# Two conditioned layers: forgetting attention, then a state-space mixer, with MLPs

A Trainium2 kernel in raw Bass, and a series of changes to it. Each change is traced through the code, then its result is given.

The kernel multiplies in high and low halves: `UH`/`UL` hold activations, `WH`/`WL` hold weight panels, and each panel sums three products into one of two PSUM slots, `pp(0)` (banks 0 and 1) or `pp(1)` (banks 2 and 3). `pp_full` counts finished slot uses and `pp_free` counts emptied ones; the printed waits are written against a start of 2 for `pp_free`. The GpSimd engine splits weights and makes the `ada` modulation sums, while the scalar and vector engines empty PSUM and do softmax, norms and scans. In `fox`, nine rounds overlap the projection panels of one head pair with the attention of the pair before it, in 18 turns per round. `ssm` overlaps panels and scan in the same way, and SBUF offsets are shared by buffers of different phases, so semaphores and each engine's program order keep their lifetimes apart.

## The kernel

This version passes the check below. Parts that the changes do not touch are left out, as marked.

~~~python
import numpy as np
import concourse.bass as bass
from concourse import mybir
F32 = mybir.dt.float32
F32R = mybir.dt.float32r
ALU = mybir.AluOpType
ACT = mybir.ActivationFunctionType
AX = mybir.AxisListType
ds = bass.ds
P128 = 128
D = 1024
S = 1024
KT = D // P128
HALF = 512
FF = 4 * D
HEADS, DH = 16, 64
PAIRS = HEADS // 2
QB = S // P128
DI = 2 * D
GROUPS = 8
NSTATE = 128
HPG = 4
DT0 = DI + DI + 2 * GROUPS * NSTATE
MASKED = -(2.0 ** 100)
EPS = 1e-5
ALPHA = (2.0 * 2) ** 0.25
P_FOX = 1
P_WO = P_FOX + 3 * PAIRS
P_MLP0 = P_WO + KT
P_DT = P_MLP0 + 64
P_SSM = P_DT + 1
P_OUT = P_SSM + 6 * GROUPS
P_MLP1 = P_OUT + 2 * KT
P_END = P_MLP1 + 64
U_F = 8
U_FOX = U_F + 1
U_WO = U_FOX + 4 * PAIRS
U_OF_P = U_WO - P_WO
U_END = P_END + U_OF_P
ADA_JOBS = 80
class Count:
    def __init__(self, sem):
        self.sem, self.base, self.k = sem, 0, 0
    @property
    def n(self):
        return self.base + self.k
    def at(self, base):
        self.base, self.k = base, 0
    def inc(self, ins):
        ins.then_inc(self.sem, 1)
        self.k += 1
def rounds(eng, work):
    work(0, 0, True, False)
    work(1, 1, True, True)
    with eng.Fori(0, 3) as r:
        work(2 * r + 2, 0, True, True)
        work(2 * r + 3, 1, True, True)
    work(8, 0, False, True)
def build(nc, x, c, ada_w, ada_b, ln_mix_g, ln_mix_b, ln_mlp_g, ln_mlp_b, mlp_w1, mlp_w2,
# ... lines 60 to 63 left out
    def place(name, shape, dt, off):
        return nc.alloc_sbuf_tensor_at(name, shape, dt, offset=off)
    def keep(name, shape, dt=F32):
        off = top[0]
        top[0] += (int(np.prod(shape[1:])) * 4 + 31) // 32 * 32
        return place(name, shape, dt, off)
    UH, UL = keep("UH", [128, KT, S], F32R), keep("UL", [128, KT, S], F32R)
    RAW = keep("RAW", [128, 2, KT, 128])
    WH, WL = keep("WH", [128, 2, KT, 128], F32R), keep("WL", [128, 2, KT, 128], F32R)
    ADARAW, ADAACC = keep("ADARAW", [128, KT, 128]), keep("ADAACC", [128, 2, 128])
    IDF, IDR = keep("IDF", [128, 128]), keep("IDR", [128, 128], F32R)
    ONESF = keep("ONESF", [128, 128])
    MASKA = keep("MASKA", [128, 128], F32R)
    ONES2 = keep("ONES2", [128, 128], F32R)
    VEC1, VEC2, VEC3 = keep("VEC1", [128, 104]), keep("VEC2", [128, 112]), keep("VEC3", [128, 128])
    MOD = keep("MOD", [128, 96])
    COND = keep("COND", [128, 16])
    COLS = keep("COLS", [128, 4, 4, 8])
    G1 = keep("G1", [128, 4, 8])
    CBH = keep("CBH", [128, 32])
    DCOL = keep("DCOL", [128, 16])
    DALL = keep("DALL", [128, 32])
    SMALL = keep("SMALL", [128, 16])
    NEGM, RSUM, RINV = keep("NEGM", [128, 8]), keep("RSUM", [128, 8]), keep("RINV", [128, 8])
    OSUM = keep("OSUM", [64, 256])
    W0 = top[0]
    K = 1024
    def at(name, shape, kb, dt=F32):
        return place(name, shape, dt, W0 + int(kb * K))
    HH, HL = at("HH", [128, KT, S], 0, F32R), at("HL", [128, KT, S], 32, F32R)
    Y0, Y1 = at("Y0", [128, KT, S], 0), at("Y1", [128, KT, S], 32)
    R = at("R", [128, KT, S], 64)
    TA, TB, SQ = at("TA", [128, S], 96), at("TB", [128, S], 100), at("SQ", [128, S], 104)
    LA, LB, LM = at("LA", [128, S], 0), at("LB", [128, S], 4), at("LM", [128, S], 12)
    U32 = at("U32", [128, 2, HALF], 8)
    LV, LS = at("LV", [128, S], 16), at("LS", [128, S], 20)
    XIN = at("XIN", [128, KT, D], 0)
    ADA0 = at("ADA0", [128, KT, 2 * D], 32)
    RST = at("RST", [128, 2, S], 96)
    XU = at("XU", [128, 2, S], 32)
    VIN = at("VIN", [128, 3, 128], 104)
    QH, QL = at("QH", [128, 2, S], 32, F32R), at("QL", [128, 2, S], 40, F32R)
    KH, KL = at("KH", [128, 2, S], 48, F32R), at("KL", [128, 2, S], 56, F32R)
    VV = at("VV", [128, 2, QB, 2, 2, DH], 64, F32R)
    VT = at("VT", [128, S], 80)
    PE_ = at("PEXP", [128, S], 84)
    PN = at("PN", [128, 2, S], 88)
    PT = at("PT", [128, QB, 2, 128], 96, F32R)
    NCR = at("NCR", [128, S], 104, F32R)
    FZ, FM, FE, FU = (at(n, [128, S], 84 + 4 * i) for i, n in enumerate(("FZ", "FM", "FE", "FU")))
    FL, FC = at("FL", [128, S], 100), at("FC", [128, S], 80)
    FNH, FNL = at("FNH", [128, S], 36, F32R), at("FNL", [128, S], 44, F32R)
    OST = at("OST", [128, 2, D], 24)
    XS = [at("XS0", [128, 2, S], 0), at("XS1", [128, 2, S], 48)]
    BC = [at("BC0", [128, 2, S], 8), at("BC1", [128, 2, S], 56)]
    XP = at("XP", [128, 3 + S + 1], 16)
    CT, TT = at("CT", [128, S], 20.25), at("TT", [128, S], 24.25)
    YR = at("YR", [128, 2, 2, S], 32)
    ES, MS, CS = at("ES", [128, HPG, 128], 64), at("MS", [128, HPG, 128], 66), at("CS", [128, HPG, 128], 68)
    XD, XE = at("XD", [128, 256], 70), at("XE", [128, 256], 71)
    BT = at("BT", [128, 128], 72)
    HS, HT = at("HS", [128, 256], 73), at("HT", [128, 256], 74)
    AROW = at("AROW", [128, S], 75, F32R)
    SEL = at("SEL", [128, 8, 128], 79, F32R)
    MASKS = at("MASKS", [128, HPG, 128], 83, F32R)
    TDT, TAC, TDE = (at(n, [128, QB, 32], 85 + i) for i, n in enumerate(("TDT", "TAC", "TDE")))
    SQ2, RS2 = at("SQ2", [128, S], 88), at("RS2", [128, S], 92)
    SELF, MASKF = at("SELF", [128, 8, 128], 104), at("MASKF", [128, HPG, 128], 32)
    DZ, DE, DU, DL = (at(n, [128, S], 48 + 4 * i) for i, n in enumerate(("DZ", "DE", "DU", "DL")))
    DTT, ACS, EAC, DDE = (at(n, [128, S], kb) for n, kb in (("DTT", 88), ("ACS", 92), ("EAC", 96), ("DDE", 100)))
    RWH = [at("RWH0", [128, S], 40, F32R), at("RWH1", [128, S], 64, F32R)]
    RWL = [at("RWL0", [128, S], 44, F32R), at("RWL1", [128, S], 68, F32R)]
    assert W0 + 108 * K <= nc.sbuf_usable_end, (W0, nc.sbuf_usable_end)
    XSCR = nc.dram_tensor("xscr", (2, KT, 128, S), F32).ap()
    CSCR = nc.dram_tensor("cscr", (HEADS, 2, S), F32).ap()
    ASCR = nc.dram_tensor("ascr", (4, GROUPS * HPG, S), F32).ap()
    YSCR = nc.dram_tensor("yscr", (2 * KT, 128, S), F32).ap()
    PS = nc.alloc_psum_tensor("PS", [128, 8 * HALF], F32)
    def bank(b, n=1):
        return PS[:, b * HALF:(b + n) * HALF]
    def pp(slot):
        return bank(2 * slot, 2)
    SEM = {}
    def sem(name):
        if name not in SEM:
            SEM[name] = nc.alloc_semaphore(name)
        return SEM[name]
# ... lines 151 to 157 left out
    FOXW, WOW, SSMW, SOUTW = w_pan
    W1W = [mlp_w1[i].rearrange("(k p) n -> p k n", p=128) for i in range(2)]
    W2W = [mlp_w2[i].rearrange("(k p) n -> p k n", p=128) for i in range(2)]
    ADAW = [ada_w[i].rearrange("(k p) n -> p k n", p=128) for i in range(2)]
    with nc.Block() as block:
# ... lines 163 to 226 left out
            def load_ssm(g, j):
                c0, step = ((2 * DI, 128), (2 * DI + D, 128), (DI, 256), (DI + 128, 256), (0, 256), (128, 256))[j]
                load(P_SSM + 6 * g + j, (P_SSM + j) % 2, SSMW[:, :, ds(step * g + c0, 128)])
# ... lines 230 to 242 left out
            def load_out(f, m, k):
                load(P_OUT + 8 * f + m, (P_OUT + k) % 2, SOUTW[:, 8 * f:8 * f + 8, ds(128 * m, 128)])
# ... lines 245 to 255 left out
        def _(pool):
            ch = Count(sem("pool_c"))
            def do(ins):
                ch.inc(ins)
                pool.wait_ge(ch.sem, ch.n)
# ... lines 261 to 283 left out
            def panel(P, par, U2):
                split(P, par, (U2, 8 * P + (16 - 8 * par)))
            cond = COND[:, 0:8].unsqueeze(2).broadcast_to([128, KT, 128])
            def ada(n, slot):
                pool.wait_ge(ada_in, 16 * n + 16)
                pool.wait_ge(ada_ev, n + 1)
                s = sem("ada_c")
                v = ADARAW[:]
                steps = [lambda: pool.tensor_tensor(v, v, cond, ALU.mult),
                         lambda: pool.tensor_tensor(v[:, 0:4], v[:, 0:4], v[:, 4:8], ALU.add),
                         lambda: pool.tensor_tensor(v[:, 0:2], v[:, 0:2], v[:, 2:4], ALU.add)]
                for i, f in enumerate(steps):
                    f().then_inc(s, 1)
                    pool.wait_ge(s, 3 * n + i + 1)
                pool.tensor_tensor(ADAACC[:, slot], v[:, 0], v[:, 1], ALU.add).then_inc(ada_done, 1)
# ... lines 299 to 309 left out
            def to_u(m, src):
                pool.tensor_scalar(UH[:, m], src[:, m], 1.0, 1.0, ALU.mult, ALU.mult).then_inc(sem("uhp"), 1)
            pool.wait_ge(pp_full, U_WO - 1)
            for m in range(KT):
                pool.wait_ge(sem("pv_ev"), 8 * (m + 1) + 1)
                to_u(m, Y0)
                pool.wait_ge(sem("uhp"), m + 1)
                pool.tensor_tensor(UL[:, m], Y0[:, m], UH[:, m].bitcast(F32), ALU.subtract).then_inc(sem("ulp"), 1)
            def panels(P0, P1, ada_too=False):
                with pool.Fori(0, (P1 - P0) // 2) as r:
                    for k in range(2):
                        panel(2 * r + (P0 + k), (P0 + k) % 2, 2 * r + (P0 - 2 + k + U_OF_P + 1))
                        if ada_too:
                            ada(2 * r + (P0 - 1 + k), (P0 - 1 + k) % 2)
            def low(n):
                for h in range(2):
                    v = slice(h * HALF, (h + 1) * HALF)
                    for k in range(KT):
                        pool.wait_ge(sem("uh"), 8 + 16 * n + 8 * h + k + 1)
                        pool.tensor_tensor(UL[:, k, v], U32[:, k % 2], UH[:, k, v].bitcast(F32), ALU.subtract).then_inc(sem("ul"), 1)
            panels(27, P_MLP0 + 2, True)
            low(0)
# ... lines 332 to 337 left out
            def do2(ins):
                ch2.inc(ins)
                pool.wait_ge(ch2.sem, ch2.n)
# ... lines 341 to 353 left out
            panel(P_OUT + 1, (P_OUT + 1) % 2, P_OUT - 1 + U_OF_P + 1)
            for m in range(KT):
                pool.wait_ge(sem(f"y0_in{m}"), 16)
                to_u(m, Y0)
                pool.wait_ge(sem("uhp"), KT + m + 1)
                pool.tensor_tensor(UL[:, m], Y0[:, m], UH[:, m].bitcast(F32), ALU.subtract).then_inc(sem("ulp"), 1)
            for m in range(KT):
                if m < 6:
                    P = P_OUT + 2 + m
                    panel(P, P % 2, P - 2 + U_OF_P + 1)
                pool.wait_ge(sem(f"y1_in{m}"), 16)
                pool.wait_ge(sem("ulp"), 2 * KT)
                pool.tensor_scalar(HH[:, m], Y1[:, m], 1.0, 1.0, ALU.mult, ALU.mult).then_inc(sem("hhp"), 1)
                pool.wait_ge(sem("hhp"), m + 1)
                pool.tensor_tensor(HL[:, m], Y1[:, m], HH[:, m].bitcast(F32), ALU.subtract).then_inc(sem("hlp"), 1)
            panels(P_OUT + 8, P_MLP1 + 2)
            low(2)
            panels(P_MLP1 + 2, P_END)
        @block.tensor
        def _(pe):
            def panel(slot, par, xh, xl, lo=0, hi=48, wait_k=None, wait_h=None):
                P_ = pp(slot)
                if wait_h is not None:
                    for h in range(2):
                        for k in range(KT):
                            wait_h(h, k)
                            v = slice(h * HALF, (h + 1) * HALF)
                            for j, (w, m) in enumerate(((WH, xh), (WH, xl), (WL, xh))):
                                mm = pe.matmul(P_[:, v], w[:, par, k, :], m[:, k, v], start=(k == 0 and j == 0),
                                               stop=(k == KT - 1 and j == 2))
                    return mm
                for n in range(lo, hi):
                    k, j = divmod(n, 6)
                    if j == 0 and wait_k is not None:
                        wait_k(k)
                    w, v, h = ((WH, xh, 0), (WH, xh, 1), (WH, xl, 0), (WH, xl, 1), (WL, xh, 0), (WL, xh, 1))[j]
                    mm = pe.matmul(P_[:, h * HALF:(h + 1) * HALF], w[:, par, k, :], v[:, k, h * HALF:(h + 1) * HALF],
                                   start=(k == 0 and j < 2), stop=(k == KT - 1 and j >= 4))
                return mm
            def begin(P, U, ahead=1):
                pe.wait_ge(w_split, P + 1)
                pe.wait_ge(pp_free, U + ahead)
            def two_panels(P, ul0):
                for k in range(2):
                    begin(P + k, P + k + U_OF_P)
                for h in range(2):
                    v = slice(h * HALF, (h + 1) * HALF)
                    for i in range(KT):
                        pe.wait_ge(sem("uh"), ul0 + 8 * h + i + 1)
                        for n, (w, m) in enumerate(((WH, UH), (WL, UH), (WH, UL))):
                            if n == 2:
                                pe.wait_ge(sem("ul"), ul0 + 8 * h + i + 1)
                            for k in range(2):
                                mm = pe.matmul(pp((P + k + U_OF_P) % 2)[:, v], w[:, (P + k) % 2, i, :], m[:, i, v],
                                               start=(i == 0 and n == 0), stop=(i == KT - 1 and n == 2))
                                if h == 1 and i == KT - 1 and n == 2:
                                    mm.then_inc(pp_full, 1)
            def ada(n, slot):
                pe.wait_ge(ada_done, n + 1)
                pe.wait_ge(ada_ev, n + 2)
                pe.matmul(bank(7)[:, 0:1], ADAACC[:, slot], ONESF[:, 0:1], start=True, stop=True).then_inc(ada_ps, 1)
# ... lines 415 to 428 left out
            for k in range(KT):
                pe.wait_ge(pp_free, k + 1)
                for t in range(QB):
                    mm = pe.transpose(pp(k % 2)[:, t * 128:(t + 1) * 128], XIN[:, t, k * 128:(k + 1) * 128], IDF[:])
                mm.then_inc(pp_full, 1)
            begin(0, U_F)
            panel(0, 0, UH, UL, wait_k=lambda k: pe.wait_ge(sem("ul"), k + 1)).then_inc(pp_full, 1)
            def fox(it, par, panels, attend):
                a = it - 1
                pb, ab = par, 1 - par
                p0 = 1 + par
                u0 = 4 * it + U_FOX
                def filler(n):
                    j, i = divmod(n, 12)
                    if not panels or i == 11:
                        return
                    lo, hi = 48 * i // 11, 48 * (i + 1) // 11
                    if i == 0:
                        begin(3 * it + (P_FOX + j), u0 + j, 2)
                    mm = panel(0, (p0 + j) % 2, UH, UL, lo, hi)
                    if hi == 48:
                        mm.then_inc(pp_full, 1)
                        ada(3 * it + j, (par + j) % 2)
                def scores(t):
# ... lines 453 to 468 left out
                def turn(t, b):
                    s, i = divmod(t, QB)
                    u = 12 * s + [0, 1, 2, 3, 4, 6, 8, 10][i] + b
                    if b == 0:
                        pe.wait_ge(sem("p"), 16 * a + (t + 2))
                        pe.wait_ge(sem("ptl"), 24 * a + (u + 1))
                    for j in range(4 * b, min(4 * b + 4, i + 1)):
                        mm = pe.transpose(bank(4 + b)[:, 128 * (j % 4):128 * (j % 4) + 128], PN[:, t % 2, 128 * j:128 * j + 128], IDF[:])
                    mm.then_inc(sem("pt"), 1)
# ... lines 478 to 499 left out
                        if 1 <= t <= 16:
                            turn(t - 1, 0)
                    filler(2 * t)
                    if attend and 1 <= t <= 16 and (t - 1) % QB >= 4:
                        turn(t - 1, 1)
                    filler(2 * t + 1)
                if panels:
                    pe.wait_ge(pp_free, u0 + (3 + 2))
                    for j in range(QB):
                        mm = pe.transpose(pp(0)[:, 128 * j:128 * j + 128], VT[:, 128 * j:128 * j + 128], IDF[:])
                    mm.then_inc(pp_full, 1)
            rounds(pe, fox)
            def stats(n):
                pe.wait_ge(sem("sqd"), 7 * (n + 1))
                for q, v in enumerate((TA, TB)):
                    for h in range(2):
                        mm = pe.matmul(bank(4 + 2 * q + h), ONESF[:], v[:, h * HALF:(h + 1) * HALF], start=True, stop=True)
                mm.then_inc(sem("stats"), 1)
            with pe.Fori(0, KT // 2) as r:
                for k in range(2):
                    P = P_WO + k
                    begin(2 * r + P, 2 * r + (P + U_OF_P), 1)
                    panel((P + U_OF_P) % 2, P % 2, UH, UL, wait_k=(lambda i: pe.wait_ge(sem("ulp"), i + 1)) if k == 0 else None).then_inc(pp_full, 1)
                    ada(2 * r + (24 + k), k % 2)
            pe.wait_ge(ada_ev, 32 + 2)
            stats(0)
            def mlp(layer, P0, ul0):
                def one(off, expr, k, xh, xl, ada_too, wait_k=None, wait_h=None):
                    P = P0 + off + k
                    begin(expr + P, expr + (P + U_OF_P), 1)
                    panel((P + U_OF_P) % 2, P % 2, xh, xl, wait_k=wait_k, wait_h=wait_h).then_inc(pp_full, 1)
                    if ada_too:
                        ada(expr + (32 + off + k), k)
# ... lines 533 to 540 left out
                def second(ada_too, f):
                    with pe.Fori(0, KT // 2) as r:
                        for k in range(2):
                            one(8, 16 * f + 2 * r, k, HH, HL, ada_too,
                                wait_k=(lambda i: pe.wait_ge(sem("hl"), 8 * f + (32 * layer + i + 3))) if k == 0 else None)
                ada_too = layer == 0
                first(ada_too, 0)
# ... lines 548 to 559 left out
            stats(1)
            two_panels(P_DT, 24)
            def ssm(it, par, panels, scan):
                g = it - 1
                xs, bc = XS[1 - par], BC[1 - par]
                SG, EB, TR, YB = bank(4), bank(5), bank(6), bank(7)
                def filler(lo, hi):
                    if not panels:
                        i = lo // 18 - 4
                        a, b = 8 * i, 8 * i + 8
                        for k in range(2):
                            a_, b_ = max(a, 48 * k), min(b, 48 * k + 48)
                            if 0 <= a_ < b_:
                                if a_ == 48 * k:
                                    begin(P_OUT + k, P_OUT + k + U_OF_P)
                                mm = panel((P_OUT + k + U_OF_P) % 2, (P_OUT + k) % 2, UH, UL, a_ - 48 * k, b_ - 48 * k,
                                           wait_k=(lambda t: pe.wait_ge(sem("ulp"), KT + t + 1)) if k == 0 else None)
                                if b_ == 48 * k + 48:
                                    mm.then_inc(pp_full, 1)
                        return
                    for j in range(0 if scan else 1, 6):
                        a, b = max(lo, 48 * j), min(hi, 48 * j + 48)
                        if a < b:
                            P = P_SSM + j
                            if a == 48 * j:
                                begin(6 * it + P, 6 * it + (P + U_OF_P), 1)
                            mm = panel((P + U_OF_P) % 2, P % 2, UH, UL, a - 48 * j, b - 48 * j)
                            if b == 48 * j + 48:
                                mm.then_inc(pp_full, 1)
                for cnk in range(QB):
                    if scan:
# ... lines 591 to 603 left out
                        mm.then_inc(sem("eb"), 1)
                        pe.wait_ge(sem("ms"), 8 * g + (cnk + 1))
                        pe.transpose(TR[:, 0:128], xs[:, 0, l], IDF[:])
                        pe.transpose(TR[:, 128:256], xs[:, 1, l], IDF[:])
                        pe.transpose(TR[:, 256:384], bc[:, 0, l], IDF[:])
                        pe.matmul(TR[:, 384:512], bc[:, 0, l], bc[:, 1, l], start=True, stop=True).then_inc(sem("tr"), 1)
                    filler(36 * cnk, 36 * cnk + 18)
                    if scan:
                        pe.wait_ge(sem("ms"), 8 * g + (cnk + 2))
                        pe.wait_ge(sem("yev"), 8 * g + (cnk + 1))
                        for h in range(HPG):
                            o, t = YB[:, 128 * h:128 * h + 128], slice(128 * (h // 2), 128 * (h // 2) + 128)
                            pe.matmul(o, XD[:, t], MS[:, h], start=True, stop=False)
                            mm = pe.matmul(o, HS[:, t], CS[:, h], start=False, stop=True)
                        mm.then_inc(sem("yps"), 1)
                        if cnk < QB - 1:
                            pe.matmul(SG[:, 0:256], BT[:], XE[:], start=True, stop=True).then_inc(sem("st"), 1)
                    filler(36 * cnk + 18, 36 * cnk + 36)
                if scan:
                    pe.wait_ge(sem("ysq"), g + 1)
                    pe.wait_ge(sem("hs"), 8 * g + 9)
                    for h in range(2):
                        mm = pe.matmul(bank(4 + h), ONESF[:], SQ2[:, h * HALF:(h + 1) * HALF], start=True, stop=True)
                    mm.then_inc(sem("rms"), 1)
# ... lines 628 to 635 left out
            for f, (xh, xl) in enumerate(((UH, UL), (HH, HL))):
                with pe.Fori(1 - f, KT // 2) as r:
                    for k in range(2):
                        P = P_OUT + 8 * f + k
                        begin(2 * r + P, 2 * r + (P + U_OF_P), 1)
                        panel((P + U_OF_P) % 2, P % 2, xh, xl,
                              wait_k=(lambda i: pe.wait_ge(sem("hlp"), i + 1)) if f == 1 and k == 0 else None).then_inc(pp_full, 1)
            stats(2)
            mlp(1, P_MLP1, 40)
            stats(3)
            for t in range(QB):
# ... lines 647 to 649 left out
                for k in range(KT):
                    mm = pe.transpose(pp((U_END + t) % 2)[:, k * 128:(k + 1) * 128], R[:, k, t * 128:(t + 1) * 128], IDF[:])
                mm.then_inc(pp_full, 1)
        def v_flat(ps):
            return ps.rearrange("p (b d) -> p b d", d=DH)
        def v_part(par, part):
            return VV[:, par].rearrange("p j s c d -> p (j s) c d")[:, :, part]
        def uses(t):
            s, i = divmod(t, QB)
            return 12 * s + [0, 1, 2, 3, 4, 6, 8, 10][i]
        EVICT = {2: 0, 3: 1, 4: 2, 6: 3, 7: 4}
        @block.scalar
        def _(act):
            own = Count(sem("act_c"))
            def link(ins):
                own.inc(ins)
                act.wait_ge(own.sem, own.n)
# ... lines 667 to 672 left out
            for k in range(KT):
                act.wait_ge(pp_full, k + 1)
                if k >= 2:
                    act.wait_ge(sem("ul"), k - 1)
                    act.wait_ge(xsp0[k % 2], 16 * (k // 2))
                ps = pp(k % 2)
                link(act.activation(XU[:, k % 2], ps, ACT.Identity, bias=MOD[:, k:k + 1], scale=COLS[:, 3, 0, k:k + 1]))
                act.activation(UH[:, k], XU[:, k % 2], ACT.Copy).then_inc(sem("uh"), 1)
                act.activation(RST[:, k % 2], ps, ACT.Copy, scale=ALPHA).then_inc(pp_free, 1)
                act.wait_ge(pp_free, k + 3)
                act.dma_start(XSCR[0, k], RST[:, k % 2]).then_inc(xsp0[k % 2], 16)
            q96 = slice(96, 128)
            def log1p_exp(n, m, e, u, l):
                act.wait_ge(sem("sp_m"), n + 1)
                act.activation(e[q96], m[q96], ACT.Exp, scale=-1.0).then_inc(sem("sp_e"), 1)
                act.wait_ge(sem("sp_u"), n + 1)
                link(act.activation(l[q96], u[q96], ACT.Ln))
                act.wait_ge(sem("sp_r"), n + 1)
                act.activation(u[q96], l[q96], ACT.Exp, scale=-1.0).then_inc(sem("sp_l"), 1)
            log1p_exp(0, FM, FE, FU, FL)
            act.wait_ge(sem("fcum"), 1)
            act.activation(FNH[q96], FC[q96], ACT.Copy).then_inc(sem("fnh"), 1)
            act.wait_ge(sem("fnh"), 1)
            act.dma_start(CSCR[:, 0, :], FNH[112:128, :].bitcast(F32)).then_inc(sem("cscr"), 16)
            act.wait_ge(sem("fnl"), 1)
            act.dma_start(CSCR[:, 1, :], FNL[112:128, :].bitcast(F32)).then_inc(sem("cscr"), 16)
            act.wait_ge(sem("cscr"), 32)
            act.wait_ge(sem("consts"), 2)
            def load_ncr(pair):
                for s in range(2):
                    src = CSCR[ds(2 * pair + s, 1)].rearrange("a b n -> (a b) n")
                    act.dma_start(NCR[64 * s:64 * s + 2, :].bitcast(F32), src).then_inc(sem("ncr_in"), 16)
            load_ncr(0)
            def fox(it, par, panels, attend):
                a = it - 1
                u0 = 4 * it + U_FOX
                def take(j):
                    act.wait_ge(pp_full, u0 + (j + 1))
                    if j == 2:
                        act.activation(VT[:], pp(0), ACT.Copy).then_inc(pp_free, 1)
                        act.wait_ge(pp_full, u0 + 4)
                        act.activation(v_part(par, 0), v_flat(pp(0)), ACT.Copy).then_inc(sem("qkvh"), 1)
                    else:
                        act.activation((QH, KH)[j][:, par], pp(0), ACT.Copy, scale=(DH ** -0.5, 1.0)[j]).then_inc(sem("qkvh"), 1)
                def hi(t, b):
                    nb = min(4, t % QB + 1 - 4 * b)
                    act.wait_ge(sem("pt"), 24 * a + (uses(t) + b + 1))
                    act.activation(PT[:, 4 * b:4 * b + nb, 0], bank(4 + b)[:, 0:128 * nb].rearrange("p (a b) -> p a b", b=128),
                                   ACT.Copy).then_inc(sem("pth"), 1)
                for t in range(18):
                    if attend:
                        if 1 <= t <= 16:
                            hi(t - 1, 0)
                        if t >= 2 and t % 2 == 1:
                            act.wait_ge(sem("pv"), 16 * a + (t - 1))
                            act.activation(OSUM[:].rearrange("p (b q) -> p b q", q=128),
                                           bank(6)[0:64].rearrange("p (b c q) -> p b c q", b=2, q=128)[:, :, 0],
                                           ACT.Copy).then_inc(sem("ocopy"), 1)
                        if t < 16:
                            n = 128 * (t % QB + 1)
                            act.wait_ge(sem("mx"), 16 * a + (t + 1))
                            act.wait_ge(sem("p"), 16 * a + (t + 1))
                            act.activation(PE_[:, 0:n], bank(2, 2)[:, 0:n], ACT.Exp, bias=NEGM[:, t % 2:t % 2 + 1],
                                           accum_out=RSUM[:, t % 2:t % 2 + 1]).then_inc(sem("exp"), 1)
                            if t == 15 and panels:
                                load_ncr(it)
                        if 1 <= t <= 16 and (t - 1) % QB >= 4:
                            hi(t - 1, 1)
                    if panels and t in (5, 11, 17):
                        take(t // 6)
            rounds(act, fox)
            def reload(n, m0=0, m1=KT):
                for m in range(m0, m1):
                    act.dma_start(R[:, m], XSCR[n, m]).then_inc(sem(f"r_in{m}"), 16)
            def squares(n, U):
                for m in range(KT):
# ... lines 749 to 756 left out
            def result(t):
                act.wait_ge(pp_full, U_END + t + 1)
                if t >= 2:
                    act.wait_ge(outd[t % 2], 16 * (t // 2))
                act.activation(OST[:, t % 2], pp((U_END + t) % 2), ACT.Copy).then_inc(pp_free, 1)
                act.wait_ge(pp_free, U_END + t + 3)
                act.dma_start(out[0, 128 * t:128 * t + 128, :], OST[:, t % 2]).then_inc(outd[t % 2], 16)
            def norm(n, to_scratch=None, last=False):
                act.wait_ge(sem("stats"), n + 1)
                for h in range(2):
                    act.activation(LS[:, h * HALF:(h + 1) * HALF], bank(4 + h), ACT.Square, scale=1.0 / D).then_inc(sem("ls"), 1)
                for h in range(2):
                    v = slice(h * HALF, (h + 1) * HALF)
                    act.wait_ge(sem("lv"), 2 * n + h + 1)
                    link(act.activation(LV[:, v], LV[:, v], ACT.Ln))
                for h in range(2):
                    v = slice(h * HALF, (h + 1) * HALF)
                    act.activation(LA[:, v], LV[:, v], ACT.Exp, scale=-0.5).then_inc(sem("la"), 1)
                for h in range(2):
                    v = slice(h * HALF, (h + 1) * HALF)
                    for k in range(KT):
                        act.wait_ge(sem("xn"), 16 * n + 8 * h + k + 1)
                        if last:
                            if h == 1 and k % 2 == 0:
                                result(k // 2)
                            act.activation(R[:, k, v], R[:, k, v], ACT.Identity, bias=VEC2[:, 56 + k:57 + k],
                                           scale=VEC2[:, 40 + k:41 + k]).then_inc(sem("rfin"), 1)
                            continue
                        e = 8 * h + k
                        act.wait_ge(sem("ul"), 8 + 16 * n + e - 1)
                        link(act.activation(U32[:, k % 2], R[:, k, v], ACT.Identity, bias=COLS[:, n, 1, k:k + 1],
                                            scale=COLS[:, n, 0, k:k + 1]))
                        act.activation(UH[:, k, v], U32[:, k % 2], ACT.Copy).then_inc(sem("uh"), 1)
                if last:
                    return
# ... lines 792 to 801 left out
            def mlp_act(layer, U0):
                c0 = own.n
                with act.Fori(0, 4) as f:
                    with act.Fori(0, KT // 2) as r:
                        own.at(c0 + 8 * f + 2 * r)
                        for k in range(2):
                            U = 16 * f + 2 * r + (U0 + k)
                            T = (TA, TB)[k]
# ... lines 810 to 820 left out
            def conv_in(it, j):
                U = 6 * it + (P_SSM + j + U_OF_P)
# ... lines 823 to 849 left out
                def take(j):
                    if j < 4:
                        if not (j == 0 and not scan):
                            conv_in(it, j)
                        act.wait_ge(sem("conv"), 4 * it + (j + 1))
                        act.activation(TT[:], CT[:], ACT.Tanh).then_inc(sem("tt"), 1)
                    else:
                        ps = pp((P_SSM + j + U_OF_P) % 2)
                        act.wait_ge(pp_full, 6 * it + (P_SSM + j + U_OF_P + 1))
                        act.wait_ge(sem("silu"), 6 * it + (j + 1))
                        act.activation(CT[:], ps, ACT.Copy, scale=0.5).then_inc(sem("zh"), 1)
                        act.activation(TT[:], ps, ACT.Tanh, scale=0.5).then_inc(pp_free, 1)
# ... lines 862 to 915 left out
        def _(dve):
            own = Count(sem("dve_c"))
            def link(ins):
                own.inc(ins)
                dve.wait_ge(own.sem, own.n)
# ... lines 921 to 925 left out
            for s in ("hs", "ms", "yev", "rms_ev", "silu"):
                dve.sem_inc(sem(s), 1)
            dve.memset(SMALL[:], 0.0).then_inc(sem("small_z"), 1)
            dve.wait_ge(sem("vec_ps"), 1)
            for n, v in enumerate((VEC1, VEC2, VEC3)):
# ... lines 931 to 948 left out
            for k in range(KT):
                dve.wait_ge(sem("uh"), k + 1)
                dve.tensor_tensor(UL[:, k], XU[:, k % 2], UH[:, k].bitcast(F32), ALU.subtract).then_inc(sem("ul"), 1)
            q96 = slice(96, 128)
            def log1p_exp(n, z, m, e, u, l):
                dve.scalar_tensor_tensor(out=m[q96], in0=z[q96], scalar=-1.0, in1=z[q96], op0=ALU.mult, op1=ALU.max).then_inc(sem("sp_m"), 1)
                dve.wait_ge(sem("sp_e"), n + 1)
                dve.tensor_scalar(u[q96], e[q96], 1.0, None, ALU.add).then_inc(sem("sp_u"), 1)
                dve.wait_ge(sem("sp_u"), n + 1)
                dve.scalar_tensor_tensor(out=m[q96], in0=u[q96], scalar=-1.0, in1=e[q96], op0=ALU.add, op1=ALU.subtract).then_inc(sem("sp_r"), 1)
                dve.wait_ge(sem("sp_l"), n + 1)
                dve.wait_ge(sem("sp_r"), n + 1)
                link(dve.tensor_tensor(m[q96], m[q96], u[q96], ALU.mult))
                link(dve.tensor_tensor(l[q96], l[q96], m[q96], ALU.subtract))
            dve.wait_ge(pp_full, U_F + 1)
            for q in xsp0:
                dve.wait_ge(q, 8 * KT)
            dve.tensor_scalar(FZ[q96], pp(0)[q96], SMALL[q96, 0:1], None, ALU.add).then_inc(pp_free, 1)
            dve.wait_ge(pp_free, U_F + 3)
            log1p_exp(0, FZ, FM, FE, FU, FL)
            link(dve.tensor_scalar(FZ[q96], FZ[q96], -1.0, 0.0, ALU.mult, ALU.max))
            link(dve.tensor_tensor(FZ[q96], FZ[q96], FL[q96], ALU.add))
            link(dve.memset(FM[q96], 1.0))
            dve.tensor_tensor_scan(FC[q96], FM[q96], FZ[q96], 0.0, ALU.mult, ALU.add).then_inc(sem("fcum"), 1)
            dve.wait_ge(sem("fnh"), 1)
            dve.tensor_tensor(FNL[q96], FC[q96], FNH[q96].bitcast(F32), ALU.subtract).then_inc(sem("fnl"), 1)
            def ada(n):
                dve.wait_ge(ada_ps, n + 1)
                dve.tensor_tensor(MOD[:, ds(n + 16, 1)], bank(7)[:, 0:1], VEC1[:, ds(n + 16, 1)], ALU.add).then_inc(ada_ev, 1)
            def fox(it, par, panels, attend):
                a = it - 1
                u0 = 4 * it + U_FOX
                def take(j):
                    dve.wait_ge(sem("qkvh"), 3 * it + (j + 1))
                    if j == 0:
                        dve.scalar_tensor_tensor(out=QL[:, par], in0=pp(0), scalar=DH ** -0.5, in1=QH[:, par].bitcast(F32),
                                                 op0=ALU.mult, op1=ALU.subtract).then_inc(pp_free, 1)
                    elif j == 1:
                        dve.tensor_tensor(KL[:, par], pp(0), KH[:, par].bitcast(F32), ALU.subtract).then_inc(pp_free, 1)
                    else:
                        dve.tensor_tensor(v_part(par, 1), v_flat(pp(0)), v_part(par, 0).bitcast(F32), ALU.subtract).then_inc(pp_free, 1)
                    ada(3 * it + j)
                def lo(t, b):
                    nb = min(4, t % QB + 1 - 4 * b)
                    dve.wait_ge(sem("pth"), 24 * a + (uses(t) + b + 1))
                    dve.tensor_tensor(PT[:, 4 * b:4 * b + nb, 1], bank(4 + b)[:, 0:128 * nb].rearrange("p (a b) -> p a b", b=128),
                                      PT[:, 4 * b:4 * b + nb, 0].bitcast(F32), ALU.subtract).then_inc(sem("ptl"), 1)
                def output(t):
                    s, i = divmod(t, QB)
                    dve.wait_ge(sem("ocopy"), 8 * a + (t // 2 + 1))
                    o = bank(6).rearrange("p (b c q) -> p b c q", b=2, q=128)
                    tmp = OSUM[0:64].rearrange("p (b q) -> p b q", q=128)
                    e = 16 * a + 2 * (t // 2)
                    dve.tensor_tensor(tmp, tmp, o[0:64, :, 1], ALU.add).then_inc(sem("osum"), 1)
                    dve.wait_ge(sem("osum"), e + 1)
                    dve.tensor_tensor(tmp, tmp, o[64:128, :, 0], ALU.add).then_inc(sem("osum"), 1)
                    dve.wait_ge(sem("osum"), e + 2)
                    dst = Y0[64 * s:64 * s + 64, ds(a, 1), 128 * (i - 1):128 * (i + 1)].rearrange("p o (b q) -> p (o b) q", q=128)
                    dve.tensor_tensor(dst, tmp, o[64:128, :, 1], ALU.add).then_inc(sem("pv_ev"), 1)
                for t in range(18):
                    if attend:
                        n = 128 * (t % QB + 1)
                        v = slice(t % 2, t % 2 + 1)
                        if t < 16:
                            dve.wait_ge(sem("sc"), 16 * a + (t + 1))
                            dve.tensor_reduce(NEGM[:, v], bank(2, 2)[:, 0:n], AX.X, ALU.max, negate=True).then_inc(sem("mx"), 1)
                        if 1 <= t <= 16:
                            lo(t - 1, 0)
                        if t >= 2 and t % 2 == 1:
                            output(t - 2)
                        if t < 16:
                            dve.wait_ge(sem("exp"), 16 * a + (t + 2))
                            dve.reciprocal(RINV[:, v], RSUM[:, v]).then_inc(sem("rinv"), 1)
                            dve.wait_ge(sem("rinv"), 16 * a + (t + 1))
                            dve.tensor_scalar(PN[:, t % 2, 0:n], PE_[:, 0:n], RINV[:, v], None, ALU.mult).then_inc(sem("p"), 1)
                        if 1 <= t <= 16 and (t - 1) % QB >= 4:
                            lo(t - 1, 1)
                    if panels and t in (5, 11, 17):
                        take(t // 6)
            rounds(dve, fox)
            def columns(n, g_at, b_at, sc_at, sh_at):
                C = COLS[:, n]
                g, b = VEC2[:, g_at:g_at + 8], VEC2[:, b_at:b_at + 8]
                link(dve.tensor_scalar(C[:, 3], MOD[:, sc_at:sc_at + 8], 1.0, None, ALU.add))
                link(dve.tensor_tensor(C[:, 0], C[:, 3], g, ALU.mult))
                link(dve.tensor_tensor(C[:, 1], C[:, 3], b, ALU.mult))
                link(dve.tensor_tensor(C[:, 1], C[:, 1], MOD[:, sh_at:sh_at + 8], ALU.add))
                link(dve.tensor_scalar(C[:, 2], g, ALPHA, None, ALU.mult))
                link(dve.tensor_scalar(C[:, 3], b, ALPHA, None, ALU.mult))
            def gate(n, at_):
                link(dve.tensor_scalar(G1[:, n], MOD[:, at_:at_ + 8], 1.0, None, ALU.add))
            def add_up(n, m, U, ada_n=None):
                dve.wait_ge(pp_full, U + 1)
                if n % 2 == 0:
                    dve.wait_ge(sem(f"r_in{m}"), 16 * (n // 2 + 1))
# ... lines 1044 to 1056 left out
            def norm(n, last=False):
# ... lines 1058 to 1074 left out
                for k in range(KT):
                    dve.wait_ge(sem("uh"), 8 + 16 * n + 8 + k + 1)
                    dve.tensor_scalar(R[:, k], R[:, k], COLS[:, n, 2, k:k + 1], COLS[:, n, 3, k:k + 1], ALU.mult, ALU.add).then_inc(sem("rp"), 1)
            dve.wait_ge(ada_ev, 24 + 2)
# ... lines 1079 to 1085 left out
            def mlp_dve(layer, U0, n):
# ... lines 1087 to 1095 left out
                with dve.Fori(0, 3) as f:
                    first(f, layer == 0)
                    with dve.Fori(0, KT // 2) as r:
                        for k in range(2):
                            U = 16 * f + 2 * r + (U0 + 8 + k)
# ... lines 1101 to 1142 left out
            def ssm(it, par, panels, scan):
# ... lines 1144 to 1146 left out
                SG, EB, TR, YB = bank(4), bank(5), bank(6), bank(7)
                def heads(v, n=128):
                    return v.rearrange("p (h n) -> p h n", n=n)
                def per_head(tab, cnk, n):
                    return tab[:, cnk, ds(4 * g, HPG)].unsqueeze(2).broadcast_to([128, HPG, n])
                def take(j):
                    if j < 4:
                        col = (it + 16, it + 24, 2 * it, 2 * it + 1)[j]
                        dve.wait_ge(sem("ct"), 4 * it + (j + 1))
                        for tap in (2, 1, 0):
                            ins = dve.scalar_tensor_tensor(out=CT[:], in0=XP[:, tap:tap + S], scalar=VEC3[:, ds(col + 32 * tap, 1)],
                                                           in1=CT[:], op0=ALU.mult, op1=ALU.add)
                            if tap:
                                ins.then_inc(sem("tap"), 1)
                                dve.wait_ge(sem("tap"), 8 * it + (2 * j + 3 - tap))
                        ins.then_inc(sem("conv"), 1)
                    if j >= 4:
                        if not (isinstance(it, int) and it == 0):
                            dve.wait_ge(sem("yout"), 32 * it)
                        dve.wait_ge(pp_free, 6 * it + (P_SSM + j + U_OF_P + 3))
                        silu(j, YR[:, par, j - 4])
# ... lines 1168 to 1235 left out
            for m in range(KT):
                U = P_OUT + m + U_OF_P
# ... lines 1238 to 1247 left out
_INPUTS = ["x", "c", "ada_w", "ada_b", "ln_mix_g", "ln_mix_b", "ln_mlp_g", "ln_mlp_b", "mlp_w1", "mlp_w2",
           "fox_w_in", "fox_b_f", "fox_w_o", "ssm_w_in", "ssm_conv_w", "ssm_conv_b", "ssm_dt_bias",
           "ssm_a_log", "ssm_d", "ssm_norm_w", "ssm_w_out"]
def kernel(**inputs):
# ... lines 1252 to 1257 left out
    for name in _INPUTS:
        a = _np.ascontiguousarray(inputs[name])
        arrays[f"in_{name}_dram"] = a
        args.append(nc.dram_tensor(f"in_{name}_dram", a.shape, _mybir.dt.from_np(a.dtype), kind="ExternalInput").ap())
    args.append(nc.dram_tensor("out_0_dram", (1, S, D), _mybir.dt.float32, kind="ExternalOutput").ap())
# ... lines 1263 to 1266 left out
~~~

## The check

Each version is built for the chip and then run in the instruction-level simulator with its race detector on. The run must end, and the outputs must be finite and agree with the reference within bounds. A version can fail by a data race (a PSUM bank conflict among them), a semaphore race, a deadlock, NaN or inf, wrong values, a read of memory that it has not written, or a refusal by the build. The simulator fills memory that was never written with NaN and refuses most reads of bytes that still belong to an earlier tile.

## Change 1, to the kernel above

~~~diff
--- before.py
+++ after.py
@@ -439,10 +439,15 @@
                 p0 = 1 + par
                 u0 = 4 * it + U_FOX
                 def filler(n):
-                    j, i = divmod(n, 12)
-                    if not panels or i == 11:
+                    j, i = divmod(n, 11)
+                    if panels and n == 33:
+                        pe.wait_ge(pp_free, u0 + (3 + 2))
+                        for b in range(QB):
+                            mm = pe.transpose(pp(0)[:, 128 * b:128 * b + 128], VT[:, 128 * b:128 * b + 128], IDF[:])
+                        mm.then_inc(pp_full, 1)
+                    if not panels or i == 10 or n >= 33:
                         return
-                    lo, hi = 48 * i // 11, 48 * (i + 1) // 11
+                    lo, hi = 48 * i // 10, 48 * (i + 1) // 10
                     if i == 0:
                         begin(3 * it + (P_FOX + j), u0 + j, 2)
                     mm = panel(0, (p0 + j) % 2, UH, UL, lo, hi)
@@ -503,11 +508,6 @@
                     if attend and 1 <= t <= 16 and (t - 1) % QB >= 4:
                         turn(t - 1, 1)
                     filler(2 * t + 1)
-                if panels:
-                    pe.wait_ge(pp_free, u0 + (3 + 2))
-                    for j in range(QB):
-                        mm = pe.transpose(pp(0)[:, 128 * j:128 * j + 128], VT[:, 128 * j:128 * j + 128], IDF[:])
-                    mm.then_inc(pp_full, 1)
             rounds(pe, fox)
             def stats(n):
                 pe.wait_ge(sem("sqd"), 7 * (n + 1))
@@ -563,9 +563,9 @@
                 g = it - 1
                 xs, bc = XS[1 - par], BC[1 - par]
                 SG, EB, TR, YB = bank(4), bank(5), bank(6), bank(7)
-                def filler(lo, hi):
+                def filler(piece, lo, hi):
                     if not panels:
-                        i = lo // 18 - 4
+                        i = piece - 4
                         a, b = 8 * i, 8 * i + 8
                         for k in range(2):
                             a_, b_ = max(a, 48 * k), min(b, 48 * k + 48)
@@ -607,7 +607,7 @@
                         pe.transpose(TR[:, 128:256], xs[:, 1, l], IDF[:])
                         pe.transpose(TR[:, 256:384], bc[:, 0, l], IDF[:])
                         pe.matmul(TR[:, 384:512], bc[:, 0, l], bc[:, 1, l], start=True, stop=True).then_inc(sem("tr"), 1)
-                    filler(36 * cnk, 36 * cnk + 18)
+                    filler(2 * cnk, 36 * cnk, 36 * cnk + 14)
                     if scan:
                         pe.wait_ge(sem("ms"), 8 * g + (cnk + 2))
                         pe.wait_ge(sem("yev"), 8 * g + (cnk + 1))
@@ -618,7 +618,7 @@
                         mm.then_inc(sem("yps"), 1)
                         if cnk < QB - 1:
                             pe.matmul(SG[:, 0:256], BT[:], XE[:], start=True, stop=True).then_inc(sem("st"), 1)
-                    filler(36 * cnk + 18, 36 * cnk + 36)
+                    filler(2 * cnk + 1, 36 * cnk + 14, 36 * cnk + 36)
                 if scan:
                     pe.wait_ge(sem("ysq"), g + 1)
                     pe.wait_ge(sem("hs"), 8 * g + 9)
@@ -657,6 +657,7 @@
         def uses(t):
             s, i = divmod(t, QB)
             return 12 * s + [0, 1, 2, 3, 4, 6, 8, 10][i]
+        TAKEN = {4: 0, 10: 1, 15: 2, 17: 3}
         EVICT = {2: 0, 3: 1, 4: 2, 6: 3, 7: 4}
         @block.scalar
         def _(act):
@@ -677,9 +678,9 @@
                     act.wait_ge(xsp0[k % 2], 16 * (k // 2))
                 ps = pp(k % 2)
                 link(act.activation(XU[:, k % 2], ps, ACT.Identity, bias=MOD[:, k:k + 1], scale=COLS[:, 3, 0, k:k + 1]))
+                act.activation(RST[:, k % 2], ps, ACT.Copy, scale=ALPHA).then_inc(pp_free, 1)
                 act.activation(UH[:, k], XU[:, k % 2], ACT.Copy).then_inc(sem("uh"), 1)
-                act.activation(RST[:, k % 2], ps, ACT.Copy, scale=ALPHA).then_inc(pp_free, 1)
-                act.wait_ge(pp_free, k + 3)
+                act.wait_ge(sem("uh"), k + 1)
                 act.dma_start(XSCR[0, k], RST[:, k % 2]).then_inc(xsp0[k % 2], 16)
             q96 = slice(96, 128)
             def log1p_exp(n, m, e, u, l):
@@ -707,9 +708,11 @@
                 a = it - 1
                 u0 = 4 * it + U_FOX
                 def take(j):
-                    act.wait_ge(pp_full, u0 + (j + 1))
+                    if j < 3:
+                        act.wait_ge(pp_full, u0 + (j + 1))
                     if j == 2:
                         act.activation(VT[:], pp(0), ACT.Copy).then_inc(pp_free, 1)
+                    elif j == 3:
                         act.wait_ge(pp_full, u0 + 4)
                         act.activation(v_part(par, 0), v_flat(pp(0)), ACT.Copy).then_inc(sem("qkvh"), 1)
                     else:
@@ -738,8 +741,8 @@
                                 load_ncr(it)
                         if 1 <= t <= 16 and (t - 1) % QB >= 4:
                             hi(t - 1, 1)
-                    if panels and t in (5, 11, 17):
-                        take(t // 6)
+                    if panels and t in TAKEN:
+                        take(TAKEN[t])
             rounds(act, fox)
             def reload(n, m0=0, m1=KT):
                 for m in range(m0, m1):
@@ -961,10 +964,10 @@
                 link(dve.tensor_tensor(m[q96], m[q96], u[q96], ALU.mult))
                 link(dve.tensor_tensor(l[q96], l[q96], m[q96], ALU.subtract))
             dve.wait_ge(pp_full, U_F + 1)
+            dve.tensor_scalar(FZ[q96], pp(0)[q96], SMALL[q96, 0:1], None, ALU.add).then_inc(pp_free, 1)
+            dve.wait_ge(pp_free, U_F + 3)
             for q in xsp0:
                 dve.wait_ge(q, 8 * KT)
-            dve.tensor_scalar(FZ[q96], pp(0)[q96], SMALL[q96, 0:1], None, ALU.add).then_inc(pp_free, 1)
-            dve.wait_ge(pp_free, U_F + 3)
             log1p_exp(0, FZ, FM, FE, FU, FL)
             link(dve.tensor_scalar(FZ[q96], FZ[q96], -1.0, 0.0, ALU.mult, ALU.max))
             link(dve.tensor_tensor(FZ[q96], FZ[q96], FL[q96], ALU.add))
@@ -979,6 +982,9 @@
                 a = it - 1
                 u0 = 4 * it + U_FOX
                 def take(j):
+                    if j == 2:
+                        return
+                    j = min(j, 2)
                     dve.wait_ge(sem("qkvh"), 3 * it + (j + 1))
                     if j == 0:
                         dve.scalar_tensor_tensor(out=QL[:, par], in0=pp(0), scalar=DH ** -0.5, in1=QH[:, par].bitcast(F32),
@@ -1023,8 +1029,8 @@
                             dve.tensor_scalar(PN[:, t % 2, 0:n], PE_[:, 0:n], RINV[:, v], None, ALU.mult).then_inc(sem("p"), 1)
                         if 1 <= t <= 16 and (t - 1) % QB >= 4:
                             lo(t - 1, 1)
-                    if panels and t in (5, 11, 17):
-                        take(t // 6)
+                    if panels and t in TAKEN:
+                        take(TAKEN[t])
             rounds(dve, fox)
             def columns(n, g_at, b_at, sc_at, sh_at):
                 C = COLS[:, n]
~~~

The change spreads each `fox` panel over ten filler pieces instead of eleven, cuts each `ssm` chunk at 14 instead of 18, moves the `VT` transposes into `filler`, takes panels at the turns in `TAKEN`, and reorders the `RST`/`UH` copies and the `FZ` read. Two things are to be checked: whether `uh` at `k + 1` implies that the `RST` copy is complete before its DMA, and whether the `TAKEN` turns and `filler` pieces meet without a circular wait.

Per block the scalar engine issues the linked `XU` copy, the `RST` copy, then the `UH` copy that raises `uh`; `act.wait_ge(sem("uh"), k + 1)` precedes the store. The Trainium skill ("PSUM — Partial Sum Buffer") calls the ScalarE queue strict FIFO, so `uh` at `k + 1` stands behind the `RST` copy. The moved `FZ` read needs panel 0, hence `ul` 8 and `uh` 8, so all eight `RST` frees precede its own. `FU` and `FL`, over `RST` at 96 to 104, are still written after the `xsp0` waits.

In `fox` the panels fill pieces 0–9, 11–20 and 22–31, ending in turns 4, 10 and 15, where `take(0)` to `take(2)` stand. Pieces 11 and 22 lie in turns 5 and 11, after the frees of turns 4 and 10. Piece 33, in turn 16, needs `pp_free` at `u0 + 5`, met by turn 15's `VT` copy; `take(3)` follows in turn 17. Each wait points backwards.

In `ssm`, panel edges lie at offsets 12, 24 or 0 of a 36-matmul chunk, in the same piece whether cut at 14 or 18.

Verdict: it passes the check.

Result: the version passed the check.

## Change 2, on top of change 1

~~~diff
--- before.py
+++ after.py
@@ -111,7 +111,7 @@
     PT = at("PT", [128, QB, 2, 128], 96, F32R)
     NCR = at("NCR", [128, S], 104, F32R)
     FZ, FM, FE, FU = (at(n, [128, S], 84 + 4 * i) for i, n in enumerate(("FZ", "FM", "FE", "FU")))
-    FL, FC = at("FL", [128, S], 100), at("FC", [128, S], 80)
+    FL, FC = at("FL", [128, S], 100), at("FC", [128, S], 92)
     FNH, FNL = at("FNH", [128, S], 36, F32R), at("FNL", [128, S], 44, F32R)
     OST = at("OST", [128, 2, D], 24)
     XS = [at("XS0", [128, 2, S], 0), at("XS1", [128, 2, S], 48)]
@@ -691,19 +691,20 @@
                 act.wait_ge(sem("sp_r"), n + 1)
                 act.activation(u[q96], l[q96], ACT.Exp, scale=-1.0).then_inc(sem("sp_l"), 1)
             log1p_exp(0, FM, FE, FU, FL)
-            act.wait_ge(sem("fcum"), 1)
-            act.activation(FNH[q96], FC[q96], ACT.Copy).then_inc(sem("fnh"), 1)
-            act.wait_ge(sem("fnh"), 1)
-            act.dma_start(CSCR[:, 0, :], FNH[112:128, :].bitcast(F32)).then_inc(sem("cscr"), 16)
-            act.wait_ge(sem("fnl"), 1)
-            act.dma_start(CSCR[:, 1, :], FNL[112:128, :].bitcast(F32)).then_inc(sem("cscr"), 16)
-            act.wait_ge(sem("cscr"), 32)
-            act.wait_ge(sem("consts"), 2)
             def load_ncr(pair):
                 for s in range(2):
                     src = CSCR[ds(2 * pair + s, 1)].rearrange("a b n -> (a b) n")
                     act.dma_start(NCR[64 * s:64 * s + 2, :].bitcast(F32), src).then_inc(sem("ncr_in"), 16)
-            load_ncr(0)
+            def cumulated():
+                act.wait_ge(sem("fcum"), 1)
+                act.activation(FNH[q96], FC[q96], ACT.Copy).then_inc(sem("fnh"), 1)
+                act.wait_ge(sem("fnh"), 1)
+                act.dma_start(CSCR[:, 0, :], FNH[112:128, :].bitcast(F32)).then_inc(sem("cscr"), 16)
+                act.wait_ge(sem("fnl"), 1)
+                act.dma_start(CSCR[:, 1, :], FNL[112:128, :].bitcast(F32)).then_inc(sem("cscr"), 16)
+                act.wait_ge(sem("cscr"), 32)
+                act.wait_ge(sem("consts"), 2)
+                load_ncr(0)
             def fox(it, par, panels, attend):
                 a = it - 1
                 u0 = 4 * it + U_FOX
@@ -743,6 +744,8 @@
                             hi(t - 1, 1)
                     if panels and t in TAKEN:
                         take(TAKEN[t])
+                    if not attend and t == 4:
+                        cumulated()
             rounds(act, fox)
             def reload(n, m0=0, m1=KT):
                 for m in range(m0, m1):
@@ -973,8 +976,6 @@
             link(dve.tensor_tensor(FZ[q96], FZ[q96], FL[q96], ALU.add))
             link(dve.memset(FM[q96], 1.0))
             dve.tensor_tensor_scan(FC[q96], FM[q96], FZ[q96], 0.0, ALU.mult, ALU.add).then_inc(sem("fcum"), 1)
-            dve.wait_ge(sem("fnh"), 1)
-            dve.tensor_tensor(FNL[q96], FC[q96], FNH[q96].bitcast(F32), ALU.subtract).then_inc(sem("fnl"), 1)
             def ada(n):
                 dve.wait_ge(ada_ps, n + 1)
                 dve.tensor_tensor(MOD[:, ds(n + 16, 1)], bank(7)[:, 0:1], VEC1[:, ds(n + 16, 1)], ALU.add).then_inc(ada_ev, 1)
@@ -1031,6 +1032,9 @@
                             lo(t - 1, 1)
                     if panels and t in TAKEN:
                         take(TAKEN[t])
+                    if not attend and t == 4:
+                        dve.wait_ge(sem("fnh"), 1)
+                        dve.tensor_tensor(FNL[q96], FC[q96], FNH[q96].bitcast(F32), ALU.subtract).then_inc(sem("fnl"), 1)
             rounds(dve, fox)
             def columns(n, g_at, b_at, sc_at, sh_at):
                 C = COLS[:, n]
~~~

The change moves `FC` from offset 80 to 92 and defers the `FNH`, `FNL`, `CSCR` and `NCR` steps into turn 4 of the first `fox` round. Two things are to be checked: whether `FC` at 92 shares its bytes only with buffers not live between the scan and its last read, and whether `FNH` and `FNL` stay untouched by `QH` and `QL` writes until their DMAs finish.

`FC` at 92 covers the bytes of `FE` (84 + 4 · 2) and of `PN[:, 1]` (`PN` spans 88 to 96). The last reads of `FE` raise `sp_u` and `sp_r`, and the vector engine waits for both before the linked steps and the scan that writes `FC`. `PN` is written only under `attend`, which is false in round 0, where both reads of `FC` stand at turn 4. Round 1's `PN` writes wait for `exp`, raised by the scalar engine after `cumulated` has waited for `fnl`. The lifetimes do not meet.

`FNH` (36) is `QH[:, 1]` and `FNL` (44) is `QL[:, 1]`. Round 0 has `par` 0 and writes only 32 to 36 of `QH` and 40 to 44 of `QL`. `cumulated` waits for `cscr` at 32, the full count of both DMAs, before the scalar engine can reach round 1's `QH[:, 1]`. `QL[:, 1]` waits for `qkvh` 4, raised by that later copy.

At turn 4 both engines run `take(0)` first; then `fcum`, `fnh` and `fnl` follow in one direction, so no circle forms.

Verdict: it passes the check.

Result: the version passed the check.

## Change 3, on top of change 2

~~~diff
--- before.py
+++ after.py
@@ -678,9 +678,9 @@
                     act.wait_ge(xsp0[k % 2], 16 * (k // 2))
                 ps = pp(k % 2)
                 link(act.activation(XU[:, k % 2], ps, ACT.Identity, bias=MOD[:, k:k + 1], scale=COLS[:, 3, 0, k:k + 1]))
+                act.activation(UH[:, k], XU[:, k % 2], ACT.Copy).then_inc(sem("uh"), 1)
                 act.activation(RST[:, k % 2], ps, ACT.Copy, scale=ALPHA).then_inc(pp_free, 1)
-                act.activation(UH[:, k], XU[:, k % 2], ACT.Copy).then_inc(sem("uh"), 1)
-                act.wait_ge(sem("uh"), k + 1)
+                act.wait_ge(pp_free, k + 3)
                 act.dma_start(XSCR[0, k], RST[:, k % 2]).then_inc(xsp0[k % 2], 16)
             q96 = slice(96, 128)
             def log1p_exp(n, m, e, u, l):
~~~

The change puts the `UH` copy ahead of the `RST` copy in the first transpose loop and makes the `XSCR` store wait on `pp_free` instead of `uh`. Two things are to be checked: whether `pp_free` reaching `k + 3` implies that the `RST` copy of block `k` is complete, and whether `pp(k % 2)` and `XU` are reused only after all their readers have finished.

For block 7, `act.wait_ge(pp_free, k + 3)` asks for 10. The waits count from 2, so eight `RST` copies give 10. The next increment is the vector engine's `FZ` read, which in the version it starts from stands ahead of the `xsp0` waits. That read waits for `pp_full` 9, panel 0. Panel 0 needs `pp_free` 9, which is `RST` copies 0 to 6, and `ul` 8, which needs `uh` 8. The `UH` copy of block 7 is now issued before the `RST` copy of block 7, so `uh` 8 says nothing about that copy.

The `FZ` read can therefore raise `pp_free` from 9 to 10 and satisfy the scalar engine's wait, releasing the store of `RST[:, 1]` before its copy is complete. Nothing puts that increment behind the wait. For blocks 0 to 6 the next free is the scalar engine's own, issued after the wait.

`pp(k % 2)` is rewritten after `pp_free` reaches `k + 3`, and the linked `XU` copy precedes that free. `XU` is reused after `ul` reaches `k + 1`, behind both its readers. The break is the count of 10.

Verdict: it fails with a semaphore race.

Result: the version failed with a semaphore race.

~~~text
SemaphoreRace: DVE (I-11197) increments semaphore 104:pp_free from 10 to 11 and is not ordered after Activation (I-9151)'s wait for it >= 10, which can be met by Activation (I-9149) (incremented it to 10) and also by this update: on hardware the wait may pass after either.
~~~

## Change 4, on top of change 2

~~~diff
--- before.py
+++ after.py
@@ -357,15 +357,15 @@
                 to_u(m, Y0)
                 pool.wait_ge(sem("uhp"), KT + m + 1)
                 pool.tensor_tensor(UL[:, m], Y0[:, m], UH[:, m].bitcast(F32), ALU.subtract).then_inc(sem("ulp"), 1)
-            for m in range(KT):
-                if m < 6:
-                    P = P_OUT + 2 + m
-                    panel(P, P % 2, P - 2 + U_OF_P + 1)
-                pool.wait_ge(sem(f"y1_in{m}"), 16)
-                pool.wait_ge(sem("ulp"), 2 * KT)
-                pool.tensor_scalar(HH[:, m], Y1[:, m], 1.0, 1.0, ALU.mult, ALU.mult).then_inc(sem("hhp"), 1)
-                pool.wait_ge(sem("hhp"), m + 1)
-                pool.tensor_tensor(HL[:, m], Y1[:, m], HH[:, m].bitcast(F32), ALU.subtract).then_inc(sem("hlp"), 1)
+            for m in range(2, 8):
+                P = P_OUT + m
+                panel(P, P % 2, P - 2 + U_OF_P + 1)
+                for i in range(2 * m - 8, 2 * m - 6) if m >= 4 else ():
+                    pool.wait_ge(sem(f"y1_in{i}"), 16)
+                    pool.wait_ge(sem("ulp"), 2 * KT)
+                    pool.tensor_scalar(HH[:, i], Y1[:, i], 1.0, 1.0, ALU.mult, ALU.mult).then_inc(sem("hhp"), 1)
+                    pool.wait_ge(sem("hhp"), i + 1)
+                    pool.tensor_tensor(HL[:, i], Y1[:, i], HH[:, i].bitcast(F32), ALU.subtract).then_inc(sem("hlp"), 1)
             panels(P_OUT + 8, P_MLP1 + 2)
             low(2)
             panels(P_MLP1 + 2, P_END)
~~~

The change regroups the pool loop so that output panels 2 to 7 are split in turn, with two `HH`/`HL` blocks after each panel from `m = 4`. Two things are to be checked: whether every block 0 to 7 is still made once with its `y1_in`, `hhp` and `hlp` counts in order, and whether no `panel` wait on `pp_full` depends on an `HH` or `HL` block made later.

The loop runs `m` from 2 to 7, and `range(2 * m - 8, 2 * m - 6)` from `m = 4` gives the pairs 0,1; 2,3; 4,5; 6,7. Each block waits for its own `y1_in` and for `ulp` 16, writes `HH`, waits for `hhp` at `i + 1`, then writes `HL` and raises `hlp`. These are the only printed increments of `hhp` and `hlp`, and `i` rises by one, so each count names its block, as the tensor engine's `hlp` wait of `i + 1` needs.

`P_OUT` is 146 and `U_OF_P` is 16. Panels 148 to 153 are passed `P - 2 + U_OF_P + 1`, that is 163 to 168, the `pp_full` values of panels 146 to 151. On the tensor engine, 146 and 147 run in the last `ssm` round and 148 to 153 in the pass `f = 0`, all on `UH` and `UL`; of these only 146 waits for `ulp`, complete before this loop. `HH` and `HL` enter with panel 154 in the pass `f = 1`, and its weights are split after the loop. No `panel` wait depends on a later block.

Verdict: it passes the check.

Result: the version passed the check.

## Change 5, on top of change 2

~~~diff
--- before.py
+++ after.py
@@ -111,7 +111,7 @@
     PT = at("PT", [128, QB, 2, 128], 96, F32R)
     NCR = at("NCR", [128, S], 104, F32R)
     FZ, FM, FE, FU = (at(n, [128, S], 84 + 4 * i) for i, n in enumerate(("FZ", "FM", "FE", "FU")))
-    FL, FC = at("FL", [128, S], 100), at("FC", [128, S], 92)
+    FL, FC = at("FL", [128, S], 100), at("FC", [128, S], 80)
     FNH, FNL = at("FNH", [128, S], 36, F32R), at("FNL", [128, S], 44, F32R)
     OST = at("OST", [128, 2, D], 24)
     XS = [at("XS0", [128, 2, S], 0), at("XS1", [128, 2, S], 48)]
@@ -357,15 +357,15 @@
                 to_u(m, Y0)
                 pool.wait_ge(sem("uhp"), KT + m + 1)
                 pool.tensor_tensor(UL[:, m], Y0[:, m], UH[:, m].bitcast(F32), ALU.subtract).then_inc(sem("ulp"), 1)
-            for m in range(KT):
-                if m < 6:
-                    P = P_OUT + 2 + m
-                    panel(P, P % 2, P - 2 + U_OF_P + 1)
-                pool.wait_ge(sem(f"y1_in{m}"), 16)
-                pool.wait_ge(sem("ulp"), 2 * KT)
-                pool.tensor_scalar(HH[:, m], Y1[:, m], 1.0, 1.0, ALU.mult, ALU.mult).then_inc(sem("hhp"), 1)
-                pool.wait_ge(sem("hhp"), m + 1)
-                pool.tensor_tensor(HL[:, m], Y1[:, m], HH[:, m].bitcast(F32), ALU.subtract).then_inc(sem("hlp"), 1)
+            for m in range(2, 8):
+                P = P_OUT + m
+                panel(P, P % 2, P - 2 + U_OF_P + 1)
+                for i in range(2 * m - 8, 2 * m - 6) if m >= 4 else ():
+                    pool.wait_ge(sem(f"y1_in{i}"), 16)
+                    pool.wait_ge(sem("ulp"), 2 * KT)
+                    pool.tensor_scalar(HH[:, i], Y1[:, i], 1.0, 1.0, ALU.mult, ALU.mult).then_inc(sem("hhp"), 1)
+                    pool.wait_ge(sem("hhp"), i + 1)
+                    pool.tensor_tensor(HL[:, i], Y1[:, i], HH[:, i].bitcast(F32), ALU.subtract).then_inc(sem("hlp"), 1)
             panels(P_OUT + 8, P_MLP1 + 2)
             low(2)
             panels(P_MLP1 + 2, P_END)
~~~

The change moves `FC` from offset 92 to 80 and regroups the pool's `HH`/`HL` blocks in pairs after output panels 4 to 7. Two things are to be checked: whether every read of `FC` for `FNH` and `FNL` is complete before `VT` is written at the same offset, and whether the `HH`/`HL` blocks keep the order and counts that `hhp` and `hlp` waits assume.

`FC` at 80 has the same 4 KiB as `VT`. It is read twice, both in round 0 at turn 4: by the scalar engine for `FNH`, raising `fnh`, and by the vector engine for `FNL`, raising `fnl`. Inside `cumulated` the scalar engine waits for `fnh` 1 and `fnl` 1. `VT` is first written by that same engine in `take(2)`, which `TAKEN` places at turn 15. Ten turns lie between, and both counts were waited for first, so both reads are complete.

In the pool loop `m` = 4, 5, 6 and 7 give `i` = 0,1; 2,3; 4,5; 6,7. Each `HH` block raises `hhp` once and its wait asks for `i + 1`; each `HL` block raises `hlp` once, in the same order. The tensor engine waits for `hlp` only in the pass `f = 1`, from panel `P_OUT + 8`. The panels split inside the loop wait for output panels 0 to 5, which read `UH` and `UL`. Making blocks 0 to 2 later holds back none of those panels; block 5 alone now comes ahead of one, panel `P_OUT + 7`, and in the printed lines no output panel feeds its waits, so the counts are met.

Verdict: it passes the check.

Result: the version passed the check.

## Change 6, on top of change 2

~~~diff
--- before.py
+++ after.py
@@ -357,15 +357,15 @@
                 to_u(m, Y0)
                 pool.wait_ge(sem("uhp"), KT + m + 1)
                 pool.tensor_tensor(UL[:, m], Y0[:, m], UH[:, m].bitcast(F32), ALU.subtract).then_inc(sem("ulp"), 1)
-            for m in range(KT):
-                if m < 6:
-                    P = P_OUT + 2 + m
-                    panel(P, P % 2, P - 2 + U_OF_P + 1)
-                pool.wait_ge(sem(f"y1_in{m}"), 16)
-                pool.wait_ge(sem("ulp"), 2 * KT)
-                pool.tensor_scalar(HH[:, m], Y1[:, m], 1.0, 1.0, ALU.mult, ALU.mult).then_inc(sem("hhp"), 1)
-                pool.wait_ge(sem("hhp"), m + 1)
-                pool.tensor_tensor(HL[:, m], Y1[:, m], HH[:, m].bitcast(F32), ALU.subtract).then_inc(sem("hlp"), 1)
+            for m in range(2, 8):
+                P = P_OUT + m
+                panel(P, P % 2, P - 2 + U_OF_P + 1)
+                for i in range(2 * m - 8, 2 * m - 6) if m >= 4 else ():
+                    pool.wait_ge(sem(f"y1_in{i}"), 16)
+                    pool.wait_ge(sem("ulp"), 2 * KT)
+                    pool.tensor_scalar(HH[:, i], Y1[:, i], 1.0, 1.0, ALU.mult, ALU.mult).then_inc(sem("hhp"), 1)
+                    pool.wait_ge(sem("hhp"), i + 1)
+                    pool.tensor_tensor(HL[:, i], Y1[:, i], HH[:, i].bitcast(F32), ALU.subtract).then_inc(sem("hlp"), 1)
             panels(P_OUT + 8, P_MLP1 + 2)
             low(2)
             panels(P_MLP1 + 2, P_END)
@@ -967,15 +967,17 @@
                 link(dve.tensor_tensor(m[q96], m[q96], u[q96], ALU.mult))
                 link(dve.tensor_tensor(l[q96], l[q96], m[q96], ALU.subtract))
             dve.wait_ge(pp_full, U_F + 1)
+            for q in xsp0:
+                dve.wait_ge(q, 8 * KT)
             dve.tensor_scalar(FZ[q96], pp(0)[q96], SMALL[q96, 0:1], None, ALU.add).then_inc(pp_free, 1)
             dve.wait_ge(pp_free, U_F + 3)
-            for q in xsp0:
-                dve.wait_ge(q, 8 * KT)
             log1p_exp(0, FZ, FM, FE, FU, FL)
             link(dve.tensor_scalar(FZ[q96], FZ[q96], -1.0, 0.0, ALU.mult, ALU.max))
             link(dve.tensor_tensor(FZ[q96], FZ[q96], FL[q96], ALU.add))
             link(dve.memset(FM[q96], 1.0))
             dve.tensor_tensor_scan(FC[q96], FM[q96], FZ[q96], 0.0, ALU.mult, ALU.add).then_inc(sem("fcum"), 1)
+            dve.wait_ge(sem("fnh"), 1)
+            dve.tensor_tensor(FNL[q96], FC[q96], FNH[q96].bitcast(F32), ALU.subtract).then_inc(sem("fnl"), 1)
             def ada(n):
                 dve.wait_ge(ada_ps, n + 1)
                 dve.tensor_tensor(MOD[:, ds(n + 16, 1)], bank(7)[:, 0:1], VEC1[:, ds(n + 16, 1)], ALU.add).then_inc(ada_ev, 1)
~~~

The change regroups the pool's `HH`/`HL` blocks, puts the `xsp0` waits ahead of the `FZ` read, and adds an `fnh` wait and `FNL` subtraction before `fox` on the vector engine. Two things are to be checked: whether the `fnh` wait before `fox` can be met by `cumulated`, and whether `FNL` is not written while the `CSCR` DMA reads it.

`fnh` is raised only in `cumulated`, after the scalar engine's `take(0)` at turn 4 of round 0. That `take` needs the first Q panel, whose `begin` waits for `pp_free` 11; the `FZ` read supplies it before the new wait, and `fcum` is raised there too. So the wait before `fox` is met.

The first subtraction writes `FNL` and raises `fnl`, which releases the `CSCR[:, 1, :]` DMA. At turn 4, `if not attend and t == 4` still holds the other subtraction. Between the two the vector engine waits for `qkvh` 1, `ada_ps` 1 and `fnh` 1, none of which follows from `fnl`. The second write of `FNL` is thus unordered behind the first.

It is also unordered against the DMA's read of `FNL`, but the two writes conflict whatever the DMA's timing, so they are met first. Both subtractions read unchanged `FC` and `FNH`, so a chip would store the same bytes twice; what breaks is the race detector's rule. The pool's pairs still make blocks 0 to 7 once, in order.

Verdict: it fails with a data race.

Result: the version failed with a data race.

~~~text
RaceCondition: Single-core race (core 0)
WRITE(FNL_112) without proper synchronization with prior op WRITE(FNL_112) which is DVE instruction #32, but this WRITE is only synchronized with DVE instructions through #31.
Prior Instruction I-11220 : DVE TensorTensor wait:S[fnh]>=1 out=[dt.float32r@FNL_112_set+98304:[[1024, 32], [1, 1024]]] in=[dt.float32@FC_110_set+98304:[[1024, 32], [1, 1024]], dt.float32@FNH_111_set+98304:[[1024, 32], [1, 1024]]] op=AluOpType.subtract  update:S[fnl]++1
Current Instruction I-11226 : DVE TensorTensor wait:S[fnh]>=1 out=[dt.float32r@FNL_112_set+98304:[[1024, 32], [1, 1024]]] in=[dt.float32@FC_110_set+98304:[[1024, 32], [1, 1024]], dt.float32@FNH_111_set+98304:[[1024, 32], [1, 1024]]] op=AluOpType.subtract  update:S[fnl]++1
~~~
